# A change to a kernel

A Trainium2 kernel in raw Bass. Each change is traced through the code before it is run; then its result is given, and at the end why.

## The inputs

From the reference program:

~~~python
D_MODEL = 1024
BATCH = 1
SEQ = 256
DEPTH = 1
CHUNK = 64
N_LEFT_CHUNKS = 8
BAND = (N_LEFT_CHUNKS + 1) * CHUNK
ATT_HEADS = 8
HEAD_DIM = 64
ATT_WIDTH = ATT_HEADS * HEAD_DIM
MAX_REL = 128
SGU_BLOCK = 128
SGU_GROUPS = 8
SGU_WIDTH = 512
SGU_GROUP_DIM = SGU_WIDTH // SGU_GROUPS
IN_WIDTH = 3 * ATT_WIDTH + 2 * SGU_WIDTH
N_BRANCHES = 2
N_EXPERTS = 32
TOP_K = 4
D_EXPERT = D_MODEL
SWIGLU_LIMIT = 7.0
SWIGLU_ALPHA = 1.702
EXPERT_BLOCK = 256
N_MOD = 6
EPS = 1e-6
kernel_name = "hybrid_chunk_attn_gmlp_moe_block"
_drawn_inputs = setup_inputs
def setup_inputs(seed: int = 0) -> dict:
    key = jax.random.key(seed)
    ks = jax.random.split(key, 26)
    L, D = DEPTH, D_MODEL
    def nrm(k, shape, scale):
        return jax.random.normal(k, shape, jnp.float32) * scale
    return {
        "x": nrm(ks[0], (BATCH, SEQ, D), 1.0),
        "c": nrm(ks[1], (BATCH, D), 1.0),
        "w_ada": nrm(ks[2], (L, D, N_MOD * D), D ** -0.5),
        "b_ada": nrm(ks[3], (L, N_MOD * D), 0.02),
        "g_pre_mix": 1.0 + nrm(ks[4], (L, D), 0.05),
        "g_post_mix": 1.0 + nrm(ks[5], (L, D), 0.05),
        "w_in": nrm(ks[6], (L, D, IN_WIDTH), D ** -0.5),
        "rel_bias": nrm(ks[7], (L, ATT_HEADS, 2 * MAX_REL + 1), 0.5),
        "sgu_ln_g": 1.0 + nrm(ks[8], (L, SGU_WIDTH), 0.05),
        "sgu_ln_b": nrm(ks[9], (L, SGU_WIDTH), 0.02),
        "w_spatial": nrm(ks[10], (L, SGU_GROUPS, SGU_BLOCK, SGU_BLOCK), 0.5 * SGU_BLOCK ** -0.5),
        "b_spatial": 1.0 + nrm(ks[11], (L, SGU_GROUPS, SGU_BLOCK), 0.1),
        "w_branch_a": nrm(ks[12], (L, ATT_WIDTH, D), ATT_WIDTH ** -0.5),
        "w_branch_b": nrm(ks[13], (L, SGU_WIDTH, D), SGU_WIDTH ** -0.5),
        "w_gate": nrm(ks[14], (L, D, N_BRANCHES * D), D ** -0.5),
        "b_gate": nrm(ks[15], (L, N_BRANCHES * D), 0.02),
        "w_out": nrm(ks[16], (L, D, D), D ** -0.5),
        "g_pre_ffn": 1.0 + nrm(ks[17], (L, D), 0.05),
        "g_post_ffn": 1.0 + nrm(ks[18], (L, D), 0.05),
        "w_router": nrm(ks[19], (L, D, N_EXPERTS), D ** -0.5),
        "b_router": nrm(ks[20], (L, N_EXPERTS), 0.01),
        "w_gate_up": nrm(ks[21], (L, N_EXPERTS, D, 2 * D_EXPERT), D ** -0.5),
        "b_gate_up": nrm(ks[22], (L, N_EXPERTS, 2 * D_EXPERT), 0.02),
        "w_down": nrm(ks[23], (L, N_EXPERTS, D_EXPERT, D), D_EXPERT ** -0.5),
        "b_down": nrm(ks[24], (L, N_EXPERTS, D), 0.02),
    }
def setup_inputs(seed=0):
    import zlib
    import numpy as np
    out = dict(_drawn_inputs(seed))
    spreads = {}
    factors = {'b_gate': 4.127, 'b_gate_up': 6.096, 'b_down': 8.0, 'sgu_ln_g': 3.2, 'sgu_ln_b': 3.494}
    for name, (base, spread) in spreads.items():
        noise = np.random.default_rng([zlib.crc32(name.encode()), seed]).standard_normal(out[name].shape)
        drawn = base * np.exp(spread * noise) if base else spread * noise
        out[name] = __import__('jax').numpy.asarray(drawn.astype(out[name].dtype))
    for name, factor in factors.items():
        out[name] = (out[name] * factor).astype(out[name].dtype)
    return out
~~~

## The kernel

This version passes the check below. Parts that the changes do not touch are left out, as marked.

~~~python
from contextlib import ExitStack
import concourse.bass as bass
from concourse import mybir
ALU = mybir.AluOpType
ACT = mybir.ActivationFunctionType
F32 = mybir.dt.float32
I32 = mybir.dt.int32
BF16 = mybir.dt.bfloat16
AX = mybir.AxisListType
P = 128
TOK, D = 256, 1024
TT = TOK // P
KD = D // P
AW = 512
KA = AW // P
HEADS, HD = 8, 64
NREL = 257
GROUPS = 8
NMOD = 6
# ... lines 20 to 26 left out
LIMIT, ALPHA, EPS = 7.0, 1.702, 1e-6
NEG = -1e30
TAKEN, FILLER = -3e38, 3e38
RANK, COUNT = 2 * NEXP, 4 * NEXP
BW = 3 * P
PAGE = 4096
PAIR = 2 * P
RING = 5
PAGES = [("dve", "ada", 0, 0), ("dve", "ada", 0, 1), ("dve", "ada", 1, 0), ("dve", "ada", 1, 1)]
# ... lines 36 to 46 left out
def page_of(name, part=0, half=0):
    return [n for n, pg in enumerate(PAGES) if pg[1:] == (name, part, half)][0]
def consumed(n):
    who, name, i, _ = PAGES[n]
    if who == "dve":
        return "dve_page", sum(1 for pg in PAGES[:n + 1] if pg[0] == "dve")
    if name in ("ba", "bb"):
        return "branch", KD
# ... lines 55 to 61 stand in the diff
    with ExitStack() as ctx:
        def sb(name, shape, dt=F32):
            return ctx.enter_context(nc.sbuf_tensor(name, shape, dt))
        def psum(name, shape):
            return ctx.enter_context(nc.psum_tensor(name, shape, F32))
        def sem(name):
            return ctx.enter_context(nc.semaphore(name))
        arena = sb("arena", [P, 11 * PAGE])
        def page(n, cols=PAGE):
            return arena[:, n * PAGE:n * PAGE + cols]
        def part(start, cols):
            return arena[:, start:start + cols]
        at5 = 5 * PAGE
        x_hat = part(at5, TT * D).rearrange("p (t d) -> p t d", t=TT)
        vv = part(at5 + 2048, TT * AW).rearrange("p (t w) -> p t w", t=TT)
        ws = part(at5 + 3072, GROUPS * P).rearrange("p (g s) -> p g s", g=GROUPS)
        at6 = 6 * PAGE
        qT = part(at6, KA * TOK).rearrange("p (m t) -> p m t", m=KA)
        kT = part(at6 + 1024, KA * TOK).rearrange("p (m t) -> p m t", m=KA)
# ... lines 81 to 88 stand in the diff
        at8 = 8 * PAGE
        x_sb = part(at8, TT * D).rearrange("p (t d) -> p t d", t=TT)
        hT = part(at8 + 2048, KD * TOK).rearrange("p (k t) -> p k t", k=KD)
        mergedT = hT
        gates = part(at8 + 4096, 2 * KD * TOK).rearrange("p (m t) -> p m t", m=2 * KD)
        shift = part(at8 + 8192, D)
        scale = part(at8 + 9216, D)
# ... lines 96 to 101 left out
        mod_rows = part(at8 + 5376, P)[0:2 * KD, :]
# ... lines 103 to 108 left out
        acc = h_sb
        gain2 = sb("gain2", [P, D])
        ident = sb("ident", [P, P])
        ones = sb("ones", [P, P])
        iota = sb("iota", [P, TOK])
# ... lines 114 to 123 left out
        work = sb("work", [P, 3200])
        prob = work[:, 0:2 * BW].rearrange("p (b k) -> p b k", b=2)
        probT = work[:, 768:768 + BW]
        ln_g = work[:, 1152:1152 + AW]
        ln_b = work[:, 1664:1664 + AW]
        wr = work[:, 2176:2176 + KD * NEXP].rearrange("p (k e) -> p k e", k=KD)
        before = work[:, 2432:2432 + P]
        wr_shift = work[:, 2560:2560 + KD * NEXP].rearrange("p (k e) -> p k e", k=KD)
        scale_col = work[:, 2816:2816 + KD]
# ... lines 133 to 138 stand in the diff
        actT = work[:, 2176:2688]
        selgT = work[:, 896:1152].rearrange("p (t n) -> p t n", t=TT)
        y_sb = work[:, 1152:1664]
        hg = work[:, 1664:2176]
        glu = work[:, 1664:2176].rearrange("p (h n) -> p h n", h=2)
        lin = work[:, 2176:2688].rearrange("p (h n) -> p h n", h=2)
        sig = work[:, 2688:3200].rearrange("p (h n) -> p h n", h=2)
# ... lines 146 to 150 left out
        c_act = small[:, 0:8]
# ... lines 152 to 166 left out
        mix_gain = small[:, 136:144]
        ffn_gain = small[:, 144:152]
        mix_scale = small[:, 152:160]
        mix_shift = small[:, 160:168]
# ... lines 171 to 175 left out
        expert_rank = small[0:NEXP, 136:137]
        UP, TOKS, TURN = (0, 1), 2, 3
        pp = psum("pp", [P, 4, 512])
        po = psum("po", [P, 4, 512])
        bias_rows = nc.dram_tensor("bias_rows", [HEADS, BW], F32)
# ... lines 181 to 187 stand in the diff
        s_brow, s_bfill, s_brows, s_bias, s_bmask = (sem("s_brow"), sem("s_bfill"), sem("s_brows"),
# ... lines 189 to 195 stand in the diff
        s_ssx, s_xr, s_xhat, s_xT = sem("s_ssx"), sem("s_xr"), sem("s_xhat"), sem("s_xT")
        s_mixcol, s_hTa, s_hTv = sem("s_mixcol"), sem("s_hTa"), sem("s_hTv")
        s_proj, s_projev = sem("s_proj"), sem("s_projev")
        s_mv, s_lnsq, s_lnn, s_lng, s_lnd = sem("s_mv"), sem("s_lnsq"), sem("s_lnn"), sem("s_lng"), sem("s_lnd")
        s_sgu, s_yb = sem("s_sgu"), sem("s_yb")
# ... lines 201 to 238 left out
        def page_src(n):
            _, name, i, half = PAGES[n]
# ... lines 241 to 249 left out
        def page_k(n, k):
            cols = D if PAGES[n][1] in ("ada", "wo", "ba", "bb") else AW
            return page(n % RING)[:, k * cols:(k + 1) * cols]
        def page_landed(eng, n):
            eng.wait_ge(s_page[n % RING], 16 * (n // RING + 1))
        def page_free(eng, n):
            signal, count = consumed(n)
            eng.wait_ge({"dve_page": s_dve_page, "branch": s_br, "wo": s_wo, "proj": s_proj}[signal], count)
        def branch_bank(m):
            return pp[:, (m + 2) % 4, :]
        def xT_bank(k):
            return po[:, k // 2, (k % 2) * TOK:(k % 2 + 1) * TOK]
        block = ctx.enter_context(nc.Block())
        @block.sync
        def _(sp):
            def small_loads(n):
# ... lines 266 to 272 stand in the diff
                if n == 8:
                    sp.dma_start(gain1, g_post_mix[0:1, :].to_broadcast([P, D])).then_inc(s_gain[1], 16)
                if n == 10:
                    sp.dma_start(ln_g, sgu_ln_g[0:1, :].to_broadcast([P, AW])).then_inc(s_ln, 16)
                    sp.dma_start(ln_b, sgu_ln_b[0:1, :].to_broadcast([P, AW])).then_inc(s_ln, 16)
                    for r in range(2):
                        sp.dma_start(bsb[HD * r:HD * r + HD, :, :],
                                     bs_v[r:r + 1].to_broadcast([HD, KA, P])).then_inc(s_bs, 16)
                if n == 14:
                    sp.dma_start(scale, g_pre_ffn[0:1, :].to_broadcast([P, D])).then_inc(s_gain[2], 16)
# ... lines 283 to 292 left out
            for n in range(len(PAGES)):
# ... lines 294 to 303 left out
                    page_free(sp, n - RING)
                src = page_src(n)
                if n == 3:
                    sp.dma_start(page(n)[:, 0:2 * D].rearrange("p (k n) -> p k n", k=2),
# ... lines 308 to 313 stand in the diff
            def load_dlo(slot, e):
                sp.dma_start(dlo_w[slot].rearrange("p (g r) d -> p g (r d)", r=2),
                             dn_v[e, :, 0:2, :]).then_inc(s_dlo[slot], 16)
            def load_dhi(e):
# ... lines 318 to 322 left out
            sp.wait_ge(s_pv, HEADS)
# ... lines 324 to 372 left out
            for t in range(TT):
                for half in range(2):
                    sp.wait_ge(s_yo, 2 * t + half + 1)
                    cols = slice(half * 512, half * 512 + 512)
                    sp.dma_start(out_v[:, t, cols], y_out[:, t, cols]).then_inc(s_out, 16)
            sp.wait_ge(s_out, 32 * TT)
        @block.gpsimd
        def _(pool):
            g = nc.gpsimd
            g.memset(ident[:], 0.0).then_inc(s_pool, 1)
            g.memset(ones[:], 1.0).then_inc(s_pool, 1)
            g.memset(eps_col, EPS).then_inc(s_pool, 1)
# ... lines 385 to 394 stand in the diff
            g.iota(iota[:], pattern=[[1, TOK]], base=0, channel_multiplier=0,
                   allow_small_or_imprecise_dtypes=True).then_inc(s_const, 1)
            for group in range(4):
                pool.wait_ge(s_const, 3 + group)
                rows = bias_rows_of(group // 2, group % 2)
                g.tensor_copy(pick[rows, :, :], ident[rows, rows].rearrange("r (i a) -> r i a", a=1).to_broadcast(
                    [NBR, NBR, TB])).then_inc(s_const, 1)
# ... lines 402 to 416 stand in the diff
                g.tensor_tensor(vv[:, t, :], vv[:, t, :], ln_g, ALU.mult).then_inc(s_lng, 1)
                pool.wait_ge(s_lng, t + 1)
                g.tensor_tensor(vv[:, t, :], vv[:, t, :], ln_b, ALU.add).then_inc(s_lnd, 1)
            pool.wait_ge(s_mod_v, 3)
            pool.dma_start(gain2_dram[:, :], gain2[0:1, :]).then_inc(s_gspill, 16)
            for m in range(KD):
                pool.wait_ge(s_mg, m + 1)
                g.tensor_tensor(mergedT[:, m, :], gates[:, m, :], gates[:, KD + m, :],
# ... lines 425 to 431 stand in the diff
                   allow_small_or_imprecise_dtypes=True)
# ... lines 433 to 439 stand in the diff
            for t in range(TT):
                for half in range(2):
                    cols = slice(half * 512, half * 512 + 512)
                    pool.wait_ge(s_x1, 2 * t + half + 1)
                    g.tensor_tensor(h_sb[:, t, cols], x_sb[:, t, cols], scale[:, cols], ALU.mult).then_inc(s_hm, 1)
                for half in range(2):
                    cols = slice(half * 512, half * 512 + 512)
                    pool.wait_ge(s_hr, 2 * t + half + 1)
                    g.tensor_tensor(h_sb[:, t, cols], h_sb[:, t, cols], shift[:, cols], ALU.add).then_inc(s_h2, 1)
        @block.scalar
        def _(act):
# ... lines 451 to 454 left out
            act.dma_start(mod_rows, b_ada[:, 0:2 * D].rearrange("a (k p) -> (a k) p", p=P)).then_inc(s_modrows, 16)
            act.wait_ge(s_cact, 1)
# ... lines 457 to 464 left out
            act.wait_ge(s_pool, 3)
            a.activation(rms[:, 0:2], ssq[:, 0:2], ACT.Sqrt, scale=1.0 / D, bias=eps_col).then_inc(s_ssx, 1)
            act.wait_ge(s_xr, 1)
            for t in range(TT):
                a.activation(x_hat[:, t, :], x_sb[:, t, :], ACT.Copy, scale=rstd[:, t:t + 1]).then_inc(s_xhat, 1)
            bank = 0
            def evac(dst, func, n_banks=1, **kw):
                nonlocal bank
                act.wait_ge(s_proj, bank + 1)
                a.activation(dst, pp[:, bank % 4, :], func, **kw).then_inc(s_projev, 1)
# ... lines 475 to 487 stand in the diff
                evac(wsT[:, 4 * b:4 * b + 4, :].rearrange("p g t -> p (g t)"), ACT.Copy)
            for b in range(2):
                evac(heads(kT, b), ACT.Copy)
            for t in range(TT):
                evac(v_sb[:, t, :], ACT.Copy)
            def evac_col(col):
                nonlocal bank
                act.wait_ge(s_proj, bank + 1)
                a.copy(col, pp[:, bank % 4, 0:KD]).then_inc(s_projev, 1)
# ... lines 497 to 502 left out
            act.wait_ge(s_adasum, 4)
            a.copy(shift, po[:, 0:2, :].rearrange("p b n -> p (b n)")).then_inc(s_mod_a, 1)
            act.wait_ge(s_mv, TT)
            a.activation(rms[:, 2:4], meanvar[:, :, 1], ACT.Sqrt, bias=eps_col).then_inc(s_lnsq, 1)
# ... lines 507 to 513 left out
            for h in range(HEADS):
                if h == 6:
                    evac_col(scale_col)
                for i in range(2):
                    m = 2 * h + i
                    if i == 0:
                        act.wait_ge(s_proj, bank + 1)
                    ins = a.activation(gates[:, m, :], pp[:, bank % 4, i * TOK:(i + 1) * TOK], ACT.Sigmoid,
                                       bias=bg_col[:, m:m + 1])
                ins.then_inc(s_projev, 1)
                bank += 1
                act.wait_ge(s_pT, h + 1)
                a.copy(probT, po[:, 2, 0:BW]).then_inc(s_pTev, 1)
# ... lines 527 to 529 left out
            for t in range(TT):
                for half in range(2):
                    act.wait_ge(s_wo, 1 if t == 0 else 2 + half)
                    a.activation(squares[half], po[:, 2 * t + half, :], ACT.Square,
                                 scale=float(D) ** -0.5,
# ... lines 535 to 537 left out
                a.activation(rms[:, 4 + t:5 + t], ssq[:, 3 + 2 * t:4 + 2 * t], ACT.Sqrt,
                             bias=part_ms[:, t:t + 1]).then_inc(s_rms, 1)
                for half in range(2):
                    act.wait_ge(s_x1, 2 * t + half + 1)
                    cols = slice(half * 512, half * 512 + 512)
                    a.activation(squares[half], x_sb[:, t, cols], ACT.Square,
                                 scale=float(D) ** -0.5,
# ... lines 545 to 548 left out
                a.activation(rms[:, 6 + t:7 + t], ssq[:, 7 + 2 * t:8 + 2 * t], ACT.Sqrt,
                             bias=part_ms[:, 2 + t:3 + t]).then_inc(s_rms, 1)
                act.wait_ge(s_r2, t + 1)
                for half in range(2):
                    act.wait_ge(s_hm, 2 * t + half + 1)
                    cols = slice(half * 512, half * 512 + 512)
                    a.activation(h_sb[:, t, cols], h_sb[:, t, cols], ACT.Copy,
                                 scale=rstd[:, 6 + t:7 + t]).then_inc(s_hr, 1)
            a.preload_act_table(ACT.Exp)
            for t in range(TT):
                act.wait_ge(s_ngm, t + 1)
                a.activation(expo[:, t, :], logit[:, t, 0:NEXP], ACT.Exp, bias=r1[:, t:t + 1]).then_inc(s_ex, 1)
# ... lines 561 to 570 left out
            with act.Fori(0, NEXP) as e:
                nb = act.value_load(nblk_i[0:1, bass.ds(e, 1)], min_val=1, max_val=NBLK)
                wide = act.value_load(wide_i[0:1, bass.ds(e, 1)], min_val=0, max_val=NBLK)
                def block_of(m, it, halves):
# ... lines 575 to 577 left out
                    for hh in range(2):
                        act.wait_ge(s_glu, halves[hh])
                        a.activation(sig[:, hh, 0:w // 2], glu[:, hh, 0:w // 2], ACT.Sigmoid,
                                     scale=ALPHA).then_inc(s_sig, 1)
# ... lines 582 to 604 left out
            for t in range(TT):
# ... lines 606 to 612 left out
                a.activation(part_ms[:, 2 + t:3 + t], ssq[:, 8 + 2 * t:9 + 2 * t], ACT.Identity, scale=1.0 / D,
                             bias=eps_col).then_inc(s_act, 1)
                act.wait_ge(s_sqf, 2 * t + 2)
                act.wait_ge(s_act, TT + t + 1)
                a.activation(rms[:, t:t + 1], ssq[:, 9 + 2 * t:10 + 2 * t], ACT.Sqrt, scale=1.0 / D,
                             bias=part_ms[:, 2 + t:3 + t]).then_inc(s_ssf, 1)
        @block.vector
        def _(dve):
            v = nc.vector
            chain = 0
            def link(ins):
                nonlocal chain
                chain += 1
                ins.then_inc(s_dve, 1)
                dve.wait_ge(s_dve, chain)
            dve.wait_ge(s_cT, 1)
            v.tensor_copy(c_col, pp[:, 0, 0:KD]).then_inc(s_cact, 1)
            dve.wait_ge(s_csig, 1)
            v.tensor_tensor(c_act, c_col, c_sig, ALU.mult).then_inc(s_cact, 1)
            dve.wait_ge(s_cact, 2)
            def page_sum(n, half, ks):
                pg = page_of("ada", n, half)
                for k in ks:
                    kk = 4 * half + k
                    if pg == 3 and k == 0:
                        dve.wait_ge(s_split, 16)
                    elif k == ks[0] or (pg == 3 and k == 2):
                        page_landed(dve, pg)
                    if kk == 0:
                        link(v.tensor_scalar(acc[:, n % 2, :], page_k(pg, k), c_act[:, kk:kk + 1], None, ALU.mult))
                        for h in range(2 if n >= 2 else 0):
                            rows, cols = slice(32 * h, 32 * h + NMOD), slice(512 * h, 512 * h + 512)
                            ins = v.scalar_tensor_tensor(out=acc[rows, n % 2, cols], in0=bm[h],
                                                         scalar=ident[rows, 32 * h + n:32 * h + n + 1],
                                                         in1=acc[rows, n % 2, cols], op0=ALU.mult, op1=ALU.add)
                        if n >= 2:
                            link(ins)
                        continue
                    ins = v.scalar_tensor_tensor(out=acc[:, n % 2, :], in0=page_k(pg, k), scalar=c_act[:, kk:kk + 1],
                                                 in1=acc[:, n % 2, :], op0=ALU.mult, op1=ALU.add)
                    if k < 3:
                        link(ins)
                    else:
                        ins.then_inc(s_dve_page, 1)
                        dve.wait_ge(s_dve_page, consumed(pg)[1])
            def modulation(n):
                dve.wait_ge(s_bm, 32)
                dve.wait_ge(s_adasum, n - 1)
# ... lines 661 to 666 left out
            page_sum(0, 0, range(4))
            page_sum(0, 1, range(4))
            dve.wait_ge(s_colT, 1)
            v.tensor_copy(bg_col, pp[:, 1, 0:2 * KD])
            v.tensor_copy(mix_gain, pp[:, 1, 2 * KD:3 * KD])
            v.tensor_copy(ffn_gain, pp[:, 1, 3 * KD:4 * KD]).then_inc(s_cols, 1)
# ... lines 673 to 687 stand in the diff
            dve.wait_ge(s_adasum, 3)
# ... lines 689 to 695 stand in the diff
            dve.wait_ge(s_lnsq, 1)
            link(v.reciprocal(rstd[:, 2:4], rms[:, 2:4]))
            for t in range(TT):
                v.tensor_scalar(vv[:, t, :], vv[:, t, :], meanvar[:, t, 0:1], rstd[:, 2 + t:3 + t],
                                ALU.subtract, ALU.mult).then_inc(s_lnn, 1)
            def scores_bias(h):
                dve.wait_ge(s_bmask, 1)
# ... lines 703 to 710 stand in the diff
            def normalise(h):
                dve.wait_ge(s_exp, h + 1)
                link(v.reciprocal(prc[:, h % 2, :], psm[:, h % 2, :]))
                v.tensor_scalar(prob[:, h % 2, 0:P], prob[:, h % 2, 0:P], prc[:, h % 2, 0:1], None, ALU.mult)
                v.tensor_scalar(prob[:, h % 2, P:BW], prob[:, h % 2, P:BW], prc[:, h % 2, 1:2], None,
                                ALU.mult).then_inc(s_prob, 1)
            def heads_out(m):
                dve.wait_ge(s_pv, 2 * m + 2)
# ... lines 719 to 725 stand in the diff
                dst = prob[:, 1, 0:TOK]
                link(v.tensor_tensor(dst.rearrange("p (b t) -> p b t", b=TT), src,
                                     bsb[:, m:m + 1, :].to_broadcast([P, TT, P]), ALU.add))
                v.tensor_tensor(ybT[:, m, :], ybT[:, m, :], dst, ALU.mult).then_inc(s_yb, 1)
                dve.wait_ge(s_yb, m + 1)
            for h in range(HEADS):
                if h + 1 < HEADS:
                    scores_bias(h + 1)
                normalise(h)
                if h >= 2 and h % 2 == 0:
                    heads_out(h // 2 - 1)
                n, half = 4 + h // 4, h // 2 % 2
                if h % 4 == 0:
                    dve.wait_ge(s_adasum, n - 1)
# ... lines 740 to 746 stand in the diff
            link(v.tensor_tensor(wr_shift, wr, over_experts(shift_col), ALU.mult))
            v.tensor_reduce(wr_shift_sum, wr_shift.rearrange("p k e -> p e k"), AX.X, ALU.add)
            v.tensor_tensor(wr, wr, over_experts(scale_col), ALU.mult).then_inc(s_wr2, 1)
            dve.wait_ge(s_adasum, 5)
            dve.wait_ge(s_gain[2], 16)
            v.scalar_tensor_tensor(out=scale, in0=flat2(mod_bank(4)), scalar=1.0, in1=scale,
                                   op0=ALU.add, op1=ALU.mult).then_inc(s_mod_v, 1)
            dve.wait_ge(s_adasum, 6)
            dve.wait_ge(s_gain[3], 16)
            v.tensor_tensor(gain2[:], gain2[:], flat2(mod_bank(5)), ALU.mult).then_inc(s_mod_v, 1)
            v.memset(y_sb, 0.0).then_inc(s_zero, 1)
            v.memset(selgT, 0.0).then_inc(s_zero, 1)
            for m in range(KD):
                dve.wait_ge(s_br, m + 1)
                v.tensor_tensor(gates[:, m, :], branch_bank(m)[:, 0:TOK], gates[:, m, :], ALU.mult)
                v.tensor_tensor(gates[:, KD + m, :], branch_bank(m)[:, TOK:2 * TOK], gates[:, KD + m, :],
                                ALU.mult).then_inc(s_mg, 1)
            def weigh(t, half):
                cols = slice(half * 512, half * 512 + 512)
                dve.wait_ge(s_sqh, 2 * t + half + 1)
                v.tensor_tensor(h_sb[:, t, cols], po[:, 2 * t + half, :], gain1[:, cols], ALU.mult).then_inc(s_ug, 1)
            def first_part(t, which, first, signal):
                dve.wait_ge(signal, 2 * t + 1)
                v.tensor_scalar(part_ms[:, 2 * which + t:2 * which + t + 1], ssq[:, first + 2 * t:first + 1 + 2 * t], EPS,
                                None, ALU.add).then_inc(s_part, 1)
# ... lines 772 to 775 left out
            def residual(t):
                link(rstd_of(t, 0))
                dve.wait_ge(s_ug, 2 * t + 2)
                for half in range(2):
                    cols = slice(half * 512, half * 512 + 512)
                    v.scalar_tensor_tensor(out=x_sb[:, t, cols], in0=h_sb[:, t, cols], scalar=rstd[:, 4 + t:5 + t],
                                           in1=x_sb[:, t, cols], op0=ALU.mult, op1=ALU.add).then_inc(s_x1, 1)
# ... lines 783 to 790 left out
            def choose(t):
# ... lines 792 to 795 left out
                v.tensor_scalar(r1[:, t:t + 1], top8[:, t, 0:1], -1.0, None, ALU.mult).then_inc(s_ngm, 1)
                link(v.memset(top8[:, t, TOPK:8], FILLER))
                link(v.match_replace(untaken[:, t, :], top8[:, t, :], logit[:, t, :], TAKEN))
                v.tensor_tensor(chosen[:, t, :], untaken[:, t, 0:NEXP], logit[:, t, 0:NEXP],
                                ALU.not_equal).then_inc(s_chosen, 1)
# ... lines 801 to 819 left out
            for t in range(TT):
                ins = v.tensor_scalar(gate_tab[:, t, :], expo[:, t, :], r1[:, 6 + t:7 + t], None, ALU.mult)
# ... lines 822 to 829 left out
            for w in range(2):
                ins = v.tensor_reduce(nblk_f[:, w, :], over.rearrange("p e (m w) -> p e m w", w=2)[:, :, :, 1 - w],
# ... lines 832 to 845 left out
            def block_of(m, it, halves):
# ... lines 847 to 849 left out
                for hh in range(2):
# ... lines 851 to 857 left out
                    v.scalar_tensor_tensor(out=x_lin, in0=x_lin, scalar=1.0, in1=x_glu, op0=ALU.add,
                                           op1=ALU.mult).then_inc(s_tmp, 1)
                    dve.wait_ge(s_tmp, n)
                    dve.wait_ge(s_sig, n)
                    v.tensor_tensor(x_sig, x_lin, x_sig, ALU.mult).then_inc(s_actv, 1)
            def select(places, e):
                dve.wait_ge(s_tabs, 1)
                for t in range(TT):
                    ins = v.tensor_scalar(sel[:, t, :], places, rank[:, t, e], None, ALU.is_equal)
                ins.then_inc(s_sel, 1)
                for t in range(TT):
                    for c in range(2):
                        ins = v.tensor_scalar(selg[:, t, c, :], places, rank[:, t, e], gate_tab[:, t, e], ALU.is_equal,
                                              ALU.mult)
                ins.then_inc(s_selg, 1)
# ... lines 873 to 905 left out
            for t in range(TT):
                dve.wait_ge(s_fin, t + 1)
                v.tensor_tensor(y_out[:, t, 512:D], po[:, 2 * t + 1, :], gain2[:, 512:D], ALU.mult).then_inc(s_uf, 1)
                dve.wait_ge(s_sqf, 2 * t + 1)
                v.tensor_tensor(y_out[:, t, 0:512], po[:, 2 * t, :], gain2[:, 0:512], ALU.mult).then_inc(s_uf, 1)
            for t in range(TT):
# ... lines 912 to 914 left out
                for half in range(2):
                    cols = slice(half * 512, half * 512 + 512)
                    v.scalar_tensor_tensor(out=y_out[:, t, cols], in0=y_out[:, t, cols], scalar=rstd[:, t:t + 1],
                                           in1=x1_back[:, t, cols], op0=ALU.mult, op1=ALU.add).then_inc(s_yo, 1)
        @block.tensor
        def _(pe):
            t_ = nc.tensor
            pe.wait_ge(s_const, 1)
            pe.wait_ge(s_c, 16)
            t_.transpose(pp[:, 0, 0:KD], c_rows, ident[0:KD, 0:KD]).then_inc(s_cT, 1)
            pe.wait_ge(s_colrows, 64)
            t_.transpose(pp[:, 1, 0:4 * KD], col_rows, ident[0:4 * KD, 0:4 * KD]).then_inc(s_colT, 1)
            bank = 0
            def next_bank():
                nonlocal bank
                if bank >= 4:
# ... lines 931 to 969 stand in the diff
                    mm = t_.matmul(po[:, 2 * (1 - n % 2) + half, :], ones[:], acc[:, n % 2, half * 512:(half + 1) * 512],
                                   start=True, stop=True)
                mm.then_inc(s_adasum, 1)
            def modulation_column(n):
                pe.wait_ge(s_dve_page, 2 * n + 2)
                ps = next_bank()
                for j in range(KD):
                    mm = t_.matmul(ps[:, j:j + 1], acc[:, n % 2, j * P:(j + 1) * P], ones[:, 0:1], start=True, stop=True)
# ... lines 978 to 991 stand in the diff
            def page_rows(name):
                pg = page_of(name)
                page_landed(pe, pg)
                for t in range(TT):
                    ps = next_bank()
                    for k in range(KD):
                        mm = t_.matmul(ps, hT[:, k, t * P:(t + 1) * P], page_k(pg, k), start=(k == 0),
                                       stop=(k == KD - 1))
                    mm.then_inc(s_proj, 1)
            page_T("q")
            pe.wait_ge(s_ws, 16)
            for b in range(2):
# ... lines 1004 to 1006 left out
                mm.then_inc(s_proj, 1)
# ... lines 1008 to 1014 left out
            def spatial():
# ... lines 1016 to 1018 left out
                for m in range(KA):
                    for r in range(2):
                        for b in range(TT):
                            g = 2 * m + r
                            col = (m % 2) * TOK + b * P
                            mm = t_.matmul(po[HD * r:HD * r + HD, 2 + m // 2, col:col + P],
                                           vv[:, b, g * HD:(g + 1) * HD], wsT[:, g, :], start=True, stop=True)
                    if m % 2:
                        mm.then_inc(s_sgu, 1)
# ... lines 1028 to 1034 stand in the diff
                t_.matmul(po[:, h % 2, 0:P], qT[r:r + HD, m, 0:P], kT[r:r + HD, m, 0:P], start=True, stop=True)
                t_.matmul(po[:, h % 2, P:BW], qT[r:r + HD, m, P:TOK], kT[r:r + HD, m, :], start=True,
                          stop=True).then_inc(s_score, 1)
            scores(0)
            scores(1)
            def gate_group(n):
                pg = page_of("gate", n // 2)
# ... lines 1042 to 1049 left out
                mm.then_inc(s_proj, 1)
            def branch(m, name, src):
                if m >= 4:
                    pe.wait_ge(s_mg, m - 3)
                else:
                    pe.wait_ge(s_projev, bank - 3 + m)
# ... lines 1056 to 1098 left out
            pe.wait_ge(s_soft, HEADS)
# ... lines 1100 to 1139 left out
            for k in range(KD):
# ... lines 1141 to 1143 left out
                if k == 1:
                    pe.wait_ge(s_wr2, 1)
                    t_.matmul(pp[:, 3, NEXP:2 * NEXP], ones[:], wr_shift_sum, start=True, stop=True,
                              skip_group_check=True).then_inc(s_rconst, 1)
# ... lines 1148 to 1151 left out
            t_.matmul(pp[:, 2, RANK:RANK + NEXP], before, chosen[:, 0, :], start=True, stop=True,
                      skip_group_check=True).then_inc(s_gfree, 2)
# ... lines 1154 to 1165 left out
            for col, table in ((RANK + NEXP, before), (COUNT, ones[:])):
                mm = t_.matmul(pp[:, 2, col:col + NEXP], table, chosen[:, 1, :], start=False, stop=True,
                               skip_group_check=True)
# ... lines 1169 to 1184 left out
            def block_of(m, it, halves, slot, landed, dhi_landed):
# ... lines 1186 to 1198 left out
                for j in range(tiles):
                    for hh in range(2):
                        rows = bias_rows_of(slot, hh)
                        r, cols = half_of(j, hh)
                        t_.matmul(pp[j * m:(j + 1) * m, UP[hh], 0:w].rearrange("p (s f) -> p s f", s=2),
                                  pick[rows, r, 0:m], bgu[rows, :, cols], start=True, stop=False,
                                  skip_group_check=True)
# ... lines 1206 to 1217 left out
                for k in range(KD):
# ... lines 1219 to 1222 left out
                    at = (k % q) * P + (k // q) * m
                    for hh in range(2):
                        for j in range(tiles):
                            r, cols = half_of(j, hh)
# ... lines 1227 to 1300 left out
~~~

## The check

Each version is built for the chip and then run in the instruction-level simulator with its race detector on. The run must end, and the outputs must be finite and agree with the reference within bounds. A version can fail by a data race, a semaphore race, a deadlock, NaN or inf, wrong values, a read of memory that it has not written, or a refusal by the build. The simulator fills memory that was never written with NaN and refuses most reads of bytes that still belong to an earlier tile.

## Change 1, to the kernel above

~~~diff
--- before.py
+++ after.py
@@ -55,7 +55,7 @@
     if name == "wo":
         return "wo", TT + 1
     turns = {"q": 0, "gate": 3 + i // 3}.get(name, 2)
-    return "proj", 4 + 2 * sum(1 for pg in PAGES[:n + 1] if pg[0] == "pe") + turns
+    return "proj", 2 * sum(1 for pg in PAGES[:n + 1] if pg[0] == "pe") + turns
 def block_program(nc, x, c, w_ada, b_ada, g_pre_mix, g_post_mix, w_in, rel_rev, sgu_ln_g, sgu_ln_b,
                   w_spatial, b_spatial, w_branch_a, w_branch_b, w_gate, b_gate, w_out, g_pre_ffn,
                   g_post_ffn, w_router, b_router, w_gate_up, b_gate_up, w_down, b_down, out):
@@ -81,8 +81,6 @@
         v_sb = part(at6 + 2048, TT * AW).rearrange("p (t w) -> p t w", t=TT)
         wsT = part(at6 + 3072, GROUPS * P).rearrange("p (g t) -> p g t", g=GROUPS)
         at7 = 7 * PAGE
-        bias_up = part(at6, HEADS * TOK).rearrange("p (h k) -> p h k", h=HEADS)
-        flip = part(at6 + 2048, P)
         bias = part(at7, HEADS * TOK).rearrange("p (h k) -> p h k", h=HEADS)
         ybT = part(at7 + 2048, KA * TOK).rearrange("p (m t) -> p m t", m=KA)
         bsb = part(at7 + 3072, KA * P).rearrange("p (m t) -> p m t", m=KA)
@@ -133,6 +131,7 @@
         shift_col = work[:, 2824:2824 + KD]
         squares = [work[:, 1664:2176], work[:, 2688:3200]]
         brow = work[0:HEADS, 0:BW]
+        brow_back = work[0:HEADS, BW:2 * BW]
         sel = work[:, 0:128].rearrange("p (t j) -> p t j", t=TT)
         selg = work[:, 128:384].rearrange("p (t c j) -> p t c j", t=TT, c=2)
         hgT = work[:, 384:896]
@@ -181,7 +180,7 @@
         gain2_dram = nc.dram_tensor("gain2_dram", [1, D], F32)
         x1_dram = nc.dram_tensor("x1_dram", [P, TT, D], F32)
         s_page = [sem(f"s_page{i}") for i in range(RING)]
-        s_dve_page, s_split = sem("s_dve_page"), sem("s_split")
+        s_dve_page, s_split, s_qsplit = sem("s_dve_page"), sem("s_split"), sem("s_qsplit")
         s_x, s_c, s_ws, s_bm = sem("s_x"), sem("s_c"), sem("s_ws"), sem("s_bm")
         s_modrows, s_colrows, s_colT, s_cols = sem("s_modrows"), sem("s_colrows"), sem("s_colT"), sem("s_cols")
         s_ln, s_bs, s_wr = sem("s_ln"), sem("s_bs"), sem("s_wr")
@@ -189,7 +188,7 @@
                                                      sem("s_bias"), sem("s_bmask"))
         s_gain = [sem(f"s_gain{i}") for i in range(4)]
         s_gspill, s_places, s_gback = sem("s_gspill"), sem("s_places"), sem("s_gback")
-        s_const, s_pool, s_flip = sem("s_const"), sem("s_pool"), sem("s_flip")
+        s_const, s_pool, s_colsum, s_acc = sem("s_const"), sem("s_pool"), sem("s_colsum"), sem("s_acc")
         s_cT, s_csig, s_cact = sem("s_cT"), sem("s_csig"), sem("s_cact")
         s_adasum, s_mod_a, s_mod_v = sem("s_adasum"), sem("s_mod_a"), sem("s_mod_v")
         s_wsm = sem("s_wsm")
@@ -266,7 +265,7 @@
                 if n == 0:
                     sp.dma_start(c_rows, c.rearrange("a (k p) -> (a k) p", p=P)).then_inc(s_c, 16)
                     sp.dma_start(brow[:, P - 1:BW], rel_rev[0]).then_inc(s_brow, 16)
-                if n == 2:
+                if n == 3:
                     sp.dma_start(x_sb, x_v).then_inc(s_x, 16)
                 if n == 6:
                     sp.dma_start(ws, w_spatial[0].rearrange("g t s -> t g s")).then_inc(s_ws, 16)
@@ -308,6 +307,12 @@
                                  src[:, 0:2, :]).then_inc(s_split, 16)
                     sp.dma_start(page(n)[:, 2 * D:4 * D].rearrange("p (k n) -> p k n", k=2),
                                  src[:, 2:4, :]).then_inc(s_page[n], 16)
+                    continue
+                if n == page_of("q"):
+                    for half, signal in enumerate((s_qsplit, s_page[n])):
+                        cols = slice(half * TOK, (half + 1) * TOK)
+                        sp.dma_start(page(n).rearrange("p (k n) -> p k n", k=KD)[:, :, cols],
+                                     src[:, :, cols]).then_inc(signal, 16)
                     continue
                 sp.dma_start(page(n % RING).rearrange("p (k n) -> p k n", k=src.shape[1]),
                              src).then_inc(s_page[n % RING], 16)
@@ -385,10 +390,6 @@
             pool.wait_ge(s_pool, 3)
             g.affine_select(out=ident[:], in_=ident[:], compare_op=ALU.not_equal, fill=1.0, base=0,
                             pattern=[[-1, P]], channel_multiplier=1).then_inc(s_const, 1)
-            g.memset(flip, 0.0).then_inc(s_pool, 1)
-            pool.wait_ge(s_pool, 4)
-            g.affine_select(out=flip, in_=flip, compare_op=ALU.not_equal, fill=1.0, base=1 - P,
-                            pattern=[[1, P]], channel_multiplier=1).then_inc(s_flip, 1)
             g.iota(tabs[:, 2, :], pattern=[[1, NEXP]], base=0, channel_multiplier=0)
             g.affine_select(out=before, in_=ones[:], compare_op=ALU.is_gt, fill=0.0, base=0,
                             pattern=[[1, P]], channel_multiplier=-1).then_inc(s_const, 1)
@@ -402,15 +403,19 @@
             pool.wait_ge(s_brow, 16)
             g.tensor_copy(brow[:, 0:P - 1], brow[:, P - 1:P].to_broadcast([HEADS, P - 1])).then_inc(s_bfill, 1)
             pool.wait_ge(s_bfill, 1)
-            pool.dma_start(bias_rows[:, :], brow).then_inc(s_brows, 16)
+            g.tensor_copy(brow_back[:, 0:BW - 1], brow[:, 0:BW - 1][:, ::-1]).then_inc(s_bfill, 1)
+            g.memset(brow_back[:, BW - 1:BW], 0.0).then_inc(s_bfill, 1)
+            pool.wait_ge(s_bfill, 3)
+            pool.dma_start(bias_rows[:, :], brow_back).then_inc(s_brows, 16)
             pool.wait_ge(s_brows, 16)
+            pool.wait_ge(s_proj, 1)
             window = bass.AP(bias_rows, 0, [[1, P], [BW, HEADS], [1, TOK]])
-            pool.dma_start(bias_up, window).then_inc(s_bias, 16)
-            pool.wait_ge(s_projev, 8)
+            pool.dma_start(bias, window).then_inc(s_bias, 16)
+            pool.wait_ge(s_projev, 4)
             g.affine_select(out=wsT, in_=wsT, compare_op=ALU.is_ge, fill=0.0, base=0,
                             pattern=[[0, GROUPS], [1, P]], channel_multiplier=-1).then_inc(s_wsm, 1)
-            pool.wait_ge(s_projev, 4)
-            g.memset(bias[0:HD, :, TOK - HD:TOK], NEG).then_inc(s_bmask, 1)
+            pool.wait_ge(s_bias, 16)
+            g.memset(bias[0:HD, :, 0:HD], NEG).then_inc(s_bmask, 1)
             for t in range(TT):
                 pool.wait_ge(s_lnn, t + 1)
                 pool.wait_ge(s_ln, 32)
@@ -425,7 +430,7 @@
                                 ALU.add).then_inc(s_merged, 1)
             pool.wait_ge(s_gspill, 16)
             g.memset(grids, -1.0).then_inc(s_pool, 1)
-            pool.wait_ge(s_pool, 5)
+            pool.wait_ge(s_pool, 4)
             g.iota(key_add, pattern=[[-1, NEXP]], base=NEXP - 1, channel_multiplier=0,
                    allow_small_or_imprecise_dtypes=True).then_inc(s_pool, 1)
             g.iota(values[:, 2, :], pattern=[[1, NEXP]], base=0, channel_multiplier=0,
@@ -433,7 +438,7 @@
             for j in range(4):
                 g.iota(place_rank[:, j:4 * RUN:4], pattern=[[1, RUN]], base=FIXED + RUN_RANK[j],
                        channel_multiplier=0, allow_small_or_imprecise_dtypes=True)
-            pool.wait_ge(s_pool, 6)
+            pool.wait_ge(s_pool, 5)
             for e in range(FIXED):
                 ins = g.memset(key_add[:, e:e + 1], 1e4 * (FIXED - e))
             ins.then_inc(s_places, 1)
@@ -475,13 +480,10 @@
                 bank += 1
             def heads(buf, b):
                 return buf[:, 2 * b:2 * b + 2, :].rearrange("p m t -> p (m t)")
-            for b in range(4):
-                if b == 3:
-                    act.wait_ge(s_mixcol, 1)
-                    for k in range(KD // 2):
-                        a.activation(hT[:, k, :], xT_bank(k), ACT.Identity, scale=mix_scale[:, k:k + 1],
-                                     bias=mix_shift[:, k:k + 1]).then_inc(s_hTa, 1)
-                evac(bias[:, 2 * b:2 * b + 2, :].rearrange("p h k -> p (h k)"), ACT.Copy)
+            for k in (0, 1, 2, 3, 6, 7):
+                act.wait_ge(s_mixcol, 1 if k < KD // 2 else 2)
+                a.activation(hT[:, k, :], xT_bank(k), ACT.Identity, scale=mix_scale[:, k:k + 1],
+                             bias=mix_shift[:, k:k + 1]).then_inc(s_hTa, 1)
             for b in range(2):
                 evac(heads(qT, b), ACT.Copy, scale=float(HD) ** -0.5)
             for b in range(2):
@@ -673,15 +675,33 @@
             dve.wait_ge(s_ssx, 1)
             v.reciprocal(rstd[:, 0:2], rms[:, 0:2]).then_inc(s_xr, 1)
             page_sum(1, 0, range(4))
-            page_sum(1, 1, range(4))
+            last = page_of("ada", 1, 1)
+            for k in range(4):
+                if k == 0:
+                    dve.wait_ge(s_split, 16)
+                if k == 2:
+                    page_landed(dve, last)
+                for c_half in range(2):
+                    cols = slice(c_half * 512, c_half * 512 + 512)
+                    ins = v.scalar_tensor_tensor(out=acc[:, 1, cols], in0=page_k(last, k)[:, cols],
+                                                 scalar=c_act[:, 4 + k:5 + k], in1=acc[:, 1, cols],
+                                                 op0=ALU.mult, op1=ALU.add)
+                    if k < 3:
+                        link(ins)
+                    elif c_half == 0:
+                        ins.then_inc(s_acc, 1)
+                    else:
+                        ins.then_inc(s_dve_page, 1)
             dve.wait_ge(s_cols, 1)
-            dve.wait_ge(s_adasum, 2)
-            v.scalar_tensor_tensor(out=mix_scale, in0=pp[:, 3, KD:2 * KD], scalar=1.0, in1=mix_gain,
-                                   op0=ALU.add, op1=ALU.mult)
-            v.tensor_copy(mix_shift, pp[:, 3, 0:KD]).then_inc(s_mixcol, 1)
-            dve.wait_ge(s_mixcol, 1)
+            for c_half in range(2):
+                ks = slice(4 * c_half, 4 * c_half + 4)
+                dve.wait_ge(s_colsum, c_half + 1)
+                v.scalar_tensor_tensor(out=mix_scale[:, ks], in0=pp[:, 3 - c_half, 4:8], scalar=1.0,
+                                       in1=mix_gain[:, ks], op0=ALU.add, op1=ALU.mult)
+                v.tensor_copy(mix_shift[:, ks], pp[:, 3 - c_half, 0:4]).then_inc(s_mixcol, 1)
+            dve.wait_ge(s_mixcol, 2)
             dve.wait_ge(s_xT, 1)
-            for k in range(KD // 2, KD):
+            for k in (4, 5):
                 v.tensor_scalar(hT[:, k, :], xT_bank(k), mix_scale[:, k:k + 1], mix_shift[:, k:k + 1],
                                 ALU.mult, ALU.add).then_inc(s_hTv, 1)
             modulation(2)
@@ -689,7 +709,7 @@
             dve.wait_ge(s_gain[1], 16)
             v.tensor_tensor(gain1, gain1, flat2(mod_bank(2)), ALU.mult).then_inc(s_mod_v, 1)
             modulation(3)
-            dve.wait_ge(s_projev, 14)
+            dve.wait_ge(s_projev, 10)
             for t in range(TT):
                 link(v.bn_stats(stats[:, t, :], vv[:, t, :]))
                 v.bn_aggr(meanvar[:, t, :], stats[:, t, :]).then_inc(s_mv, 1)
@@ -703,8 +723,8 @@
                 dve.wait_ge(s_score, h + 1)
                 if h >= 2:
                     dve.wait_ge(s_pT, h - 1)
-                v.tensor_tensor(prob[:, h % 2, 0:P], po[:, h % 2, 0:P], bias[:, h, P:TOK], ALU.add)
-                link(v.tensor_tensor(prob[:, h % 2, P:BW], po[:, h % 2, P:BW], bias[:, h, :], ALU.add))
+                v.tensor_tensor(prob[:, h % 2, 0:P], po[:, h % 2, 0:P], bias[:, h, 0:P][:, ::-1], ALU.add)
+                link(v.tensor_tensor(prob[:, h % 2, P:BW], po[:, h % 2, P:BW], bias[:, h, :][:, ::-1], ALU.add))
                 v.tensor_reduce(nmax[:, h % 2, 0:1], prob[:, h % 2, 0:P], AX.X, ALU.max, negate=True)
                 v.tensor_reduce(nmax[:, h % 2, 1:2], prob[:, h % 2, P:BW], AX.X, ALU.max,
                                 negate=True).then_inc(s_soft, 1)
@@ -719,7 +739,7 @@
                 v.tensor_copy(yaT[:, m, :], po[:, 3, 0:TOK]).then_inc(s_ya, 1)
             scores_bias(0)
             dve.wait_ge(s_bs, 32)
-            dve.wait_ge(s_projev, 16)
+            dve.wait_ge(s_projev, 12)
             for m in range(KA):
                 dve.wait_ge(s_sgu, m // 2 + 1)
                 src = po[:, 2 + m // 2, (m % 2) * TOK:(m % 2 + 1) * TOK].rearrange("p (b t) -> p b t", b=TT)
@@ -740,7 +760,7 @@
                 page_sum(n, half, range(2 * (h % 2), 2 * (h % 2) + 2))
             heads_out(KA - 1)
             dve.wait_ge(s_wr, 32)
-            dve.wait_ge(s_projev, 24)
+            dve.wait_ge(s_projev, 20)
             link(v.scalar_tensor_tensor(out=scale_col, in0=scale_col, scalar=1.0, in1=ffn_gain, op0=ALU.add, op1=ALU.mult))
             def over_experts(col):
                 return col.rearrange("p (k a) -> p k a", a=1).to_broadcast([P, KD, NEXP])
@@ -931,39 +951,39 @@
                     pe.wait_ge(s_projev, bank - 3)
                 bank += 1
                 return pp[:, (bank - 1) % 4, :]
-            def column_sums(n, at, stop=False):
-                for j in range(KD):
-                    mm = t_.matmul(at[:, j:j + 1], acc[:, n % 2, j * P:(j + 1) * P], ones[:, 0:1], start=False,
-                                   stop=stop and j == KD - 1, skip_group_check=True)
+            def column_sums(n, c_half, stop=False):
+                for j in range(4):
+                    mm = t_.matmul(pp[:, 3 - c_half, 4 * n + j:4 * n + j + 1],
+                                   acc[:, n % 2, (4 * c_half + j) * P:(4 * c_half + j + 1) * P], ones[:, 0:1], start=False,
+                                   stop=stop and j == 3, skip_group_check=True)
                 return mm
-            def flip_heads(b):
-                pe.wait_ge(s_flip, 1)
-                pe.wait_ge(s_bias, 16)
-                t_.matmul(next_bank(), flip, bias_up[:, 2 * b:2 * b + 2, :].rearrange("p h k -> p (h k)"), start=True,
-                          stop=True).then_inc(s_proj, 1)
             pe.wait_ge(s_modrows, 16)
-            t_.matmul(pp[:, 3, 0:2 * KD], mod_rows, ident[0:2 * KD, 0:2 * KD], start=True, stop=False,
-                      skip_group_check=True)
+            for c_half in range(2):
+                t_.matmul(pp[:, 3 - c_half, 0:8].rearrange("p (n j) -> p n j", n=2), mod_rows,
+                          ident[0:2 * KD, 0:2 * KD].rearrange("p (n j) -> p n j", n=2)[:, :, 4 * c_half:4 * c_half + 4],
+                          start=True, stop=False, skip_group_check=True)
             pe.wait_ge(s_pool, 2)
             pe.wait_ge(s_dve_page, 2)
-            column_sums(0, pp[:, 3, 0:KD]).then_inc(s_adasum, 1)
+            column_sums(0, 0)
+            column_sums(0, 1).then_inc(s_adasum, 1)
+            pe.wait_ge(s_cact, 1)
+            pe.wait_ge(s_const, 3)
+            def spin(n):
+                for _ in range(n):
+                    t_.matmul(pp[:, 0, :], ident[:].bitcast(BF16)[:, 0:P], iota[:].bitcast(BF16), start=True, stop=True,
+                              skip_group_check=True)
+            spin(4)
             for t in range(TT):
                 pe.wait_ge(s_xhat, t + 1)
                 for k in range(KD):
                     mm = t_.transpose(xT_bank(k)[:, t * P:(t + 1) * P], x_hat[:, t, k * P:(k + 1) * P], ident[:])
             mm.then_inc(s_xT, 1)
-            pe.wait_ge(s_cact, 1)
+            spin(6)
+            pe.wait_ge(s_acc, 1)
+            column_sums(1, 0, stop=True).then_inc(s_colsum, 1)
+            pe.wait_ge(s_dve_page, 4)
+            column_sums(1, 1, stop=True).then_inc(s_colsum, 1)
             pe.wait_ge(s_cols, 1)
-            for b in range(3):
-                flip_heads(b)
-            pe.wait_ge(s_const, 3)
-            for _ in range(16):
-                t_.matmul(pp[:, 3, 2 * KD:2 * KD + TOK], ident[:].bitcast(BF16)[:, 0:P], iota[:].bitcast(BF16)[:, 0:TOK],
-                          start=False, stop=False, skip_group_check=True)
-            pe.wait_ge(s_dve_page, 4)
-            column_sums(1, pp[:, 3, KD:2 * KD], stop=True).then_inc(s_adasum, 1)
-            pe.wait_ge(s_mixcol, 1)
-            flip_heads(3)
             def modulation_sum(n):
                 pe.wait_ge(s_dve_page, 2 * n + 2)
                 for half in range(2):
@@ -978,14 +998,21 @@
                 mm.then_inc(s_proj, 1)
             def page_T(name):
                 pg = page_of(name)
-                page_landed(pe, pg)
+                if name == "q":
+                    pe.wait_ge(s_qsplit, 16)
+                else:
+                    page_landed(pe, pg)
                 for b in range(2):
+                    if name == "q" and b:
+                        page_landed(pe, pg)
                     ps = next_bank()
                     for i in range(2):
                         m = 2 * b + i
                         for k in range(KD):
                             if name == "q" and m == 0:
-                                pe.wait_ge(s_hTa if k < KD // 2 else s_hTv, k % (KD // 2) + 1)
+                                signal, count = {4: (s_hTv, 1), 5: (s_hTv, 2), 6: (s_hTa, 5), 7: (s_hTa, 6)}.get(
+                                    k, (s_hTa, k + 1))
+                                pe.wait_ge(signal, count)
                             mm = t_.matmul(ps[:, i * TOK:(i + 1) * TOK], page_k(pg, k)[:, m * P:(m + 1) * P],
                                            hT[:, k, :], start=(k == 0), stop=(k == KD - 1))
                     mm.then_inc(s_proj, 1)
@@ -1028,7 +1055,7 @@
             def scores(h):
                 m, r = h // 2, HD * (h % 2)
                 if h == 0:
-                    pe.wait_ge(s_projev, 10)
+                    pe.wait_ge(s_projev, 6)
                     pe.wait_ge(s_mod_a, 1)
                 if h >= 2:
                     pe.wait_ge(s_soft, h - 1)
~~~

### Trace

1. Diff, hunk by hunk.
- `consumed`: the "proj" count loses its 4.
- Arena: `bias_up` and `flip` go.
- `brow_back` is added at work columns 384 to 767, rows 0 to 7.
- Semaphores: `s_qsplit`, `s_colsum` and `s_acc` come; `s_flip` goes.
- SP: `x_sb` loads at n == 3 instead of 2; page "q" comes in two column halves.
- Pool: the flip matrix goes, `brow` is reversed into `brow_back`, the window lands straight in `bias`, and the mask moves to columns 0:HD.
- Pool: `s_pool` waits 5 and 6 become 4 and 5.
- ACT: four flip evacuations go; ACT makes hT for k = 0, 1, 2, 3, 6, 7.
- DVE: `page_sum(1, 1)` is unrolled in column halves; mix columns come from pp banks 3 and 2 behind `s_colsum`; hT only for k = 4, 5.
- DVE: `s_projev` waits drop by 4, and bias is read reversed.
- PE: `column_sums` is split by half, spins are added, flips are removed, and q waits per k change.

2. Counts shifted by the four removed flip banks. Each flip was one `s_proj`, one `s_projev` and one `bank += 1` on PE and on ACT. The waits 14→10, 16→12, 24→20, 10→6, 8→4 all drop by 4, and `consumed` drops its 4. The printed waits agree. The bank number mod 4 is unchanged by removing four.

3. `s_pool`: ident, ones and eps give 3, grids gives 4, `key_add` gives 5. The new waits 4 and 5 match; ACT waits 3 and PE waits 2, both still reached.

4. Is the bias mapping still right? Let row be `brow`. Old: `bias[p,h,k] = bias_up[127-p,h,k] = row[127-p+k]`. New: `brow_back[i] = row[382-i]`, so `bias[p,h,u] = row[382-p-u]`; the reversed read takes u = 255-k, giving row[127-p+k], the same value. Old columns 128 to 255 become u = 127 to 0, which is `0:P` reversed. The old mask columns 192 to 255 become u = 0 to 63, as written. The window's highest index per head is 127+255 = 382, and index 383 is filled by the memset. DRAM stays in bounds, and `s_bias` 16 precedes the mask.

5. PSUM columns. Each half opens bank 3 or bank 2 with one start matmul over columns 0:8, holding shift at 0:4 and scale at 4:8. `column_sums(n, c_half)` adds at `4 * n + j`, so n = 0 fills 0:4 and n = 1 fills 4:8. The Trainium skill's PSUM page says a first matmul clears the whole bank's bits; each bank has just one opener, so later matmuls accumulate. DVE reads bank 3 after `s_colsum` 1 while PE may write bank 2: different banks. Bank 0 spins follow `s_cact` 1, after the DVE copy of `c_col`.

6. Does projection overwrite bank 2 or 3 before DVE has read it? The q matmuls at m == 0 wait on `s_hTv` 1 and 2, which DVE issues after `dve.wait_ge(s_mixcol, 2)`. Both reads are finished by then.

7. The hT counts: ACT order 0, 1, 2, 3, 6, 7 gives `s_hTa` 1 to 6. PE waits k+1 for k below 4, then 5 and 6 for k = 6 and 7, and `s_hTv` 1 and 2 for k = 4 and 5. Every tile is covered.

8. Who increments `s_adasum` now? Before, PE gave `column_sums(0, ...)` 1, then `column_sums(1, pp[:, 3, KD:2 * KD], stop=True).then_inc(s_adasum, 1)` made 2. `modulation_sum(n)` ends in a single `mm.then_inc(s_adasum, 1)` outside its half loop, so n = 2, 3, 4, 5 made 3, 4, 5, 6. The consumers fit exactly: DVE waits 3 for `mod_bank(2)`, ACT waits 4 for `shift` from po banks 0 and 1 (n = 3), DVE waits 5 and 6 for `mod_bank(4)` and `mod_bank(5)`.

9. After the change `column_sums(0, 1)` still increments `s_adasum` to 1. Both `column_sums(1, 0, stop=True)` and `column_sums(1, 1, stop=True)` increment only `s_colsum`. Nothing else in the diff adds an `s_adasum` increment. The sequence becomes: sum 0 → 1, sum 2 → 2, sum 3 → 3, sum 4 → 4, sum 5 → 5.

10. Do the waits move down to match? The removed `dve.wait_ge(s_adasum, 2)` was replaced by `s_colsum`, but `dve.wait_ge(s_adasum, 3)` stands between two hunks, unaltered, as do ACT's 4, the head loop's `n - 1`, and DVE's 5 and 6. None was lowered.

11. Run DVE by hand. `modulation(2)` waits for `s_adasum` 1 and passes; its two pages raise `s_dve_page` to 6. PE's `modulation_sum(2)` waits 2*2+2 = 6 and raises `s_adasum` to 2. DVE then stands at `dve.wait_ge(s_adasum, 3)`. The next increment belongs to `modulation_sum(3)`, which waits for `s_dve_page` 8, and pages 7 and 8 are summed by `modulation(3)`, which DVE issues after that very wait. DVE waits on PE and PE on DVE. The `modulation_sum` calls stand in lines left out, but with the calls n = 2 to 5 the total is 5, so even the final wait for 6 could not be met.

12. Could another increment hide in an omitted line? It would have pushed the old counts past the values that consumers use as exact readiness marks for n = 2 to 5; the old numbering accounts for six increments with none left over.

13. Remaining places. `brow_back` shares bytes with `prob`, first written after `s_bmask`, which follows the DRAM spill. DVE's `acc[:, 1]` reuse in `modulation(3)` comes after `s_colsum` 2, so PE has read it.

14. Weighing: layout, masks and bank use close. The lost `s_adasum` increment stops DVE at the wait for 3 on every schedule, with PE behind it, so a deadlock is forecast.

Verdict before the run: it deadlocks (chance of passing: 3 in 100).

### Result

The version deadlocked.

~~~text
DeadlockException: Deadlock detected!
simulate(): machine quiescent with 17 timeline(s) still parked — deadlock:
  Core 0: PE waits for DVE, DVE waits for PE.
  The program has branches, so an instruction said to be still to come may never run.
  Core 0: PE is stuck at I-1682 (EventSemaphore, just before kernel.py:997): s_dve_page (Sem105) is 6 and must be >= 8. DVE 
~~~

## Trying a fix

Steps 9 to 11 found this fault: PE stands in `modulation_sum(3)`, whose wait needs `s_dve_page` 8 and sees 6; the DVE half is cut off. `column_sums(1, 1, ...)` must signal `s_adasum` again, which keeps every later count, and DVE's second half must wait for 2 there.

~~~diff
--- before.py
+++ after.py
@@ -696,5 +696,5 @@
             for c_half in range(2):
                 ks = slice(4 * c_half, 4 * c_half + 4)
-                dve.wait_ge(s_colsum, c_half + 1)
+                dve.wait_ge((s_colsum, s_adasum)[c_half], c_half + 1)
                 v.scalar_tensor_tensor(out=mix_scale[:, ks], in0=pp[:, 3 - c_half, 4:8], scalar=1.0,
                                        in1=mix_gain[:, ks], op0=ALU.add, op1=ALU.mult)
@@ -983,5 +983,5 @@
             column_sums(1, 0, stop=True).then_inc(s_colsum, 1)
             pe.wait_ge(s_dve_page, 4)
-            column_sums(1, 1, stop=True).then_inc(s_colsum, 1)
+            column_sums(1, 1, stop=True).then_inc(s_adasum, 1)
             pe.wait_ge(s_cols, 1)
             def modulation_sum(n):
~~~

DVE reads bank 3 after `s_colsum` 1 and bank 2 after `s_adasum` 2, the mark of the last column sum. Sums 2 to 5 then reach 3 to 6, as their waits expect. `modulation_sum(2)` cannot raise the count early, since it needs `s_dve_page` 6, which DVE gives later. The remaining risk is a second fault behind the deadlock, such as a projection count in a left-out line. Chance of passing: 85 in 100.

The patched version passed the check.

The run confirms that the deadlock is gone; the patched version was not run on a chip. The patch cures the fault and keeps both halves of the split sum. Lowering the unchanged waits for 3 to 6 and the head loop's `n - 1` would be another place, with more lines; that was not run. "PE stands in `modulation_sum(3)`" is false: by the hunk headers, line 997 is the matmul in `modulation_column`, so PE stood there, with n = 3.

## Why change 1 failed

The rule, from the code: an at-least wait is met only if enough increments exist that are not ordered behind it. Before the change, one signal per modulation sum protected these lines, so each absolute count named one sum. A chip would hang too; the Trainium skill's page "Debugging Trainium Hangs" names unsatisfiable semaphore waits as a usual cause.

The trace in hindsight. The forecast was right, and steps 8 to 11 decided it. Step 11 left the place of the `modulation_sum` calls open, as they stand in left-out lines, and step 12 inferred that no hidden increment exists; the result and the repair fit both. PE was held in `modulation_column`, at the same count that `modulation_sum(3)` needs, so the circular wait of step 11 holds.

To carry over. When a change drops an increment or moves it to a new semaphore, recount, for every remaining wait on the old semaphore, the increments that are not ordered behind that wait, including unchanged waits between hunks.
